# A change to a kernel

A Trainium2 kernel in Tile. Each change is traced through the code before it is run; then its result is given, and at the end why.

## The inputs

From the reference program:

~~~python
D_MODEL = 2048
BATCH = 1
SEQ = 512
DEPTH = 1
CTX_LEN = 256
GRID_W = 64
HEAD_DIM = 128
ATT_W = (3 * D_MODEL) // 4
N_Q_HEADS = ATT_W // HEAD_DIM
N_KV_HEADS = 4
Q_PER_KV = N_Q_HEADS // N_KV_HEADS
KV_W = N_KV_HEADS * HEAD_DIM
FNET_W = D_MODEL // 4
N_FNET_GROUPS = 4
FNET_GROUP = FNET_W // N_FNET_GROUPS
ROPE_THETA = 10000.0
ROPE_AXIS_DIM = HEAD_DIM // 2
ROPE_NFREQ = ROPE_AXIS_DIM // 2
Q_BLOCK = 128
EPS = 1e-6
OFF_Q = 0
OFF_K = OFF_Q + ATT_W
OFF_V = OFF_K + KV_W
OFF_ZA = OFF_V + KV_W
OFF_UB = OFF_ZA + ATT_W
OFF_ZB = OFF_UB + FNET_W
OFF_GA = OFF_ZB + FNET_W
OFF_GB = OFF_GA + D_MODEL
IN_W = OFF_GB + D_MODEL
R_ZA = 0
R_UB = OFF_UB - OFF_ZA
R_ZB = OFF_ZB - OFF_ZA
R_GA = OFF_GA - OFF_ZA
R_GB = OFF_GB - OFF_ZA
kernel_name = "hybrid_gqa_fnet_gated_dit_block"
_drawn_inputs = setup_inputs
def setup_inputs(seed: int = 0) -> dict:
    key = jax.random.key(seed)
    ks = jax.random.split(key, 16)
    f32 = jnp.float32
    nrm = lambda k, shape, s: jax.random.normal(k, shape, f32) * s
    return {
        "x": nrm(ks[0], (BATCH, SEQ, D_MODEL), 1.0),
        "c": nrm(ks[1], (BATCH, D_MODEL), 1.0),
        "ctx": nrm(ks[2], (BATCH, CTX_LEN, D_MODEL), 1.0),
        "c_ctx": nrm(ks[3], (D_MODEL,), 1.0),
        "w_ada": nrm(ks[4], (DEPTH, D_MODEL, 3 * D_MODEL), D_MODEL ** -0.5),
        "b_ada": nrm(ks[5], (DEPTH, 3 * D_MODEL), 0.01),
        "norm_g": 1.0 + nrm(ks[6], (DEPTH, D_MODEL), 0.01),
        "w_in": nrm(ks[7], (DEPTH, D_MODEL, IN_W), D_MODEL ** -0.5),
        "q_norm_g": 1.0 + nrm(ks[8], (DEPTH, HEAD_DIM), 0.01),
        "k_norm_g": 1.0 + nrm(ks[9], (DEPTH, HEAD_DIM), 0.01),
        "w_proj_a": nrm(ks[10], (DEPTH, ATT_W, D_MODEL), ATT_W ** -0.5),
        "w_proj_b": nrm(ks[11], (DEPTH, FNET_W, D_MODEL), FNET_W ** -0.5),
        "w_out": nrm(ks[12], (DEPTH, D_MODEL, D_MODEL), D_MODEL ** -0.5),
        "final_g": 1.0 + nrm(ks[13], (D_MODEL,), 0.01),
    }
def setup_inputs(seed=0):
    import zlib
    import numpy as np
    out = dict(_drawn_inputs(seed))
    spreads = {}
    factors = {'ctx': 5.043,
     'b_ada': 8.0,
     'norm_g': 8.0,
     'q_norm_g': 8.0,
     'k_norm_g': 8.0,
     'final_g': 5.567}
    for name, (base, spread) in spreads.items():
        noise = np.random.default_rng([zlib.crc32(name.encode()), seed]).standard_normal(out[name].shape)
        drawn = base * np.exp(spread * noise) if base else spread * noise
        out[name] = __import__('jax').numpy.asarray(drawn.astype(out[name].dtype))
    for name, factor in factors.items():
        out[name] = (out[name] * factor).astype(out[name].dtype)
    return out
~~~

## The kernel

This version passes the check below. Parts that the changes do not touch are left out, as marked.

~~~python
from contextlib import ExitStack
import numpy as np
import concourse.bass as bass
import concourse.tile as tile
from concourse import mybir
from concourse._compat import with_exitstack
from concourse.masks import make_identity
F32 = mybir.dt.float32
F32R = mybir.dt.float32r
ACT = mybir.ActivationFunctionType
ALU = mybir.AluOpType
AX = mybir.AxisListType
PSUM = bass.MemoryType.PSUM
DRAM = bass.MemoryType.DRAM
P = 128
D = 2048
T = 512
C = 256
KK = D // P
HD = 128
NH = 12
NKV = 4
GQ = NH // NKV
NKEY = T + C
KT = NKEY // P
EPS = 1e-6
GRID = 64
THETA = 10000.0
O_Q, O_K, O_V, O_ZA, O_UB, O_ZB, O_GA, O_GB, IN_W = 0, 1536, 2048, 2560, 4096, 4608, 5120, 7168, 9216
START = [O_UB + P * i for i in range(4)] + [O_ZB + P * i for i in range(4)]
NS = len(START)
GROUPS = [(0, 1), (1, 1), (2, 2), (4, 4), (8, 4), (12, 4)]
RAW = 4
HL, MORE_HL = 3, 2
FORMS = ("Z5", "S2", "S3", "S4")
CHAIN = ((0, 0), (0, 1), (1, 1), (1, 0))
PRODUCTS = (("P1", "A11", 0, "a"), ("Q5", "Z5", 1, "b"), ("P2", "A12", ((1, 0),), "a"), ("Q6", "S2", 2, "b"),
            ("P7", "S3", ((0, 0),), "c"), ("Q3", "S4", ((1, 1),), "b"), ("Q4", "A22", 3, "c"))
ONE_GROUP = ("P1", "Q5", "P2", "Q6", "P7", "Q3", "Q4")
OUT_GROUP = ("P1", "P2", "Q5", "Q6", "P7", "Q3", "Q4")
BY_DVE_GATES, BY_DVE_OUT = (1,), ()
KINDS = ("qz", "qz", "qz", "gate", "gate", "kv", "gate", "gate")
NQZ, KV = 3, 5
LAST = len(KINDS) - 1
CTX_FORMS = ("A11", "Z5", "A12", "A22", "S3", "S2", "S4")
def context_piece(g, name, pc):
    n = 28 * (g - NQZ) + 4 * ONE_GROUP.index(name) + pc
    if n % 2 == 0 and 0 <= n < 8:
        return "cn", n // 2
    if n % 10 == 4 and 14 <= n < 54:
        return "cr", n // 10 - 1
CHUNKS = (0, 2, 1, 3)
P7_BY_DMA = (9,)
MORE_RAWS = {"Q5": 1, "P2": 2}
BRANCH_A, BRANCH_B = (0, 1, 2, 3, 4, 5), (6, 7)
def between(g, name, pc):
    f, ready = {"P1": ("Z5", True), "Q5": ("S3", True), "P2": ("S2", pc > 1), "Q6": ("S4", False),
                "P7": ("S4", True)}.get(name, (None, True))
    return [(f, pc % 2, ready)] if f and g == 0 and (pc > 1 or name == "P2") else []
XCH = [(0, 2), (2, 2), (4, 4), (8, 4), (12, 2), (14, 2)]
def start_pieces():
    off, r = 0, []
    for kb, nk in GROUPS:
        per = 8 // nk
        new = [(kb, nk, t, min(per, NS - t)) for t in range(0, NS, per)]
        if kb == 0:
            new = [(0, 1, 0, 2), (0, 1, 2, 6)]
        for p in new:
            cols = p[1] * p[3] * P
            r.append((off, cols) + p)
            off += cols * P
    return r
@with_exitstack
def block_kernel(ctx, tc, xT, ctx_rows, ctx_toks, x, c_row, w_ss, w_gate, vecs, qkg, rope, dft_c, dft_s,
                 w_start, w_g, w_pab, w_o, final_g, out):
    nc = tc.nc
    sb = lambda name, bufs=1, side="left": ctx.enter_context(tc.tile_pool(name=name, bufs=bufs, side=side))
    def region(name, side="left", **kw):
        st = ExitStack()
        return st, st.enter_context(tc.tile_pool(name=name, bufs=1, side=side, **kw))
    const = sb("const")
    hm = sb("hm", KK)
    wp = sb("wp")
    fm = ctx.enter_context(tc.tile_pool(name="fm", bufs=1, reuse_waits="tile"))
    whole = {}
    for n, f in enumerate(("S3", "Z5")):
        for h in range(2):
            whole[f, h] = fm.tile([P, 4, 256], F32, tag=f"s{2 * n + h}", bufs=1, name=f"{f}{h}")
    dsc = ctx.enter_context(tc.tile_pool(name="dsc", bufs=1, space=DRAM))
    gs = dsc.tile([KK, P], F32, name="gs")
    k_d = dsc.tile([KT, P, 4 * P], F32, name="k_d")
    cf_d = dsc.tile([4, P, 7, 2, P], F32, name="cf_d")
    v_d = dsc.tile([NKV, P, KT, HD], F32, name="v_d")
    q_d = dsc.tile([NQZ, 4, P, 4 * P], F32, name="q_d")
    z_d = dsc.tile([NH, P, 4, HD], F32, name="z_d")
    b_d = dsc.tile([2, P, 2, T], F32, name="b_d")
    g_d = dsc.tile([2, 2, 4, P, 1024], F32, name="g_d")
    pss, ps = region("ps", None, space=PSUM)
    cnt = [0]
    def uid(s):
        cnt[0] += 1
        return f"{s}{cnt[0]}"
    turns = {}
    def slot(pool, shape, dt=F32):
        n = turns[pool] = turns.get(pool, -1) + 1
        return pool.tile([P] + list(shape), dt, tag=f"s{n % KK}", bufs=1, name=uid("s"))
    def hm_tile(shape, dt, name):
        return slot(hm, shape[1:], dt)
    def bank(shape=(P, 512)):
        return ps.tile(list(shape), F32, tag="b1", bufs=4, name=uid("pb"))
    def bank2():
        return ps.tile([P, 512], F32, tag="b2", bufs=2, name=uid("pd"))
    def bank3():
        return ps.tile([P, 512], F32, tag="b3", bufs=2, name=uid("pc"))
    def split_from(src, hi, lo):
        nc.scalar.activation(hi, src, ACT.Copy)
        return nc.vector.tensor_tensor(lo, src, hi.bitcast(F32), op=ALU.subtract)
    todo, ahead, added = [], [], []
    chain, left = [], [0] * 4
    raw_pools, hl_pools = [(wp, RAW, "raw", RAW)], [wp] * HL
    class Piece:
        def __init__(self, key, parts, cols, n, kind="wp", stage=None, pc=0, nxt=None, dst=None, off=False, plus=None):
            self.key, self.parts, self.cols, self.n, self.kind = key, parts, cols, n, kind
            self.stage, self.pc, self.nxt, self.dst = stage, pc, nxt, dst
            self.raws, self.out, self.aside, self.off, self.plus = [], None, False, off, plus
    def stream(key, src, *a, **k):
        todo.append(Piece(key, src if isinstance(src, list) else [src], *a, **k))
    def start_load():
        e = todo[0]
        if callable(e):
            if e():
                todo.pop(0)
                return True
            return False
        used = [p for a in ahead for p, _ in a.raws]
        free = [p for p in raw_pools for _ in range(p[1] - used.count(p))]
        if len(e.parts) > len(free) or e.stage == 0 and (not chain or left[e.pc]):
            return False
        todo.pop(0)
        for p, src in zip(free, e.parts):
            raw = p[0].tile([P, 1024], F32, tag=p[2], bufs=p[3], name=uid("wr"))[:, : e.cols]
            if callable(src):
                src(raw)
            else:
                nc.sync.dma_start(raw if len(src.shape) == 2 else raw.rearrange("p (i j c) -> p i j c", i=4, j=2), src)
            e.raws.append((p, raw))
        if e.plus is not None:
            nc.gpsimd.dma_start(raw, e.plus, accum_op=ALU.add)
        if e.stage == 0:
            nc.sync.dma_start(chain[e.pc], e.first)
            left[e.pc] = 1
        ahead.append(e)
        return True
    def load_turned(dst, src, g):
        for c in range(4):
            n = P * g + 32 * c
            blocks = src[:, :, n : n + 32].rearrange("t (a i) j -> i (t a) j", a=4)
            nc.sync.dma_start(dst[32 * c : 32 * c + 32].rearrange("i (u j) -> i u j", j=32), blocks)
    def load_more():
        while todo and len(ahead) < 8 + len(added) and start_load():
            pass
    class Halves:
        def __init__(self, parts):
            self.parts = parts
        def __getitem__(self, i):
            return self.parts[i[1]]
    def int_tiles(n):
        return [Halves([pairs[2 * n + k][i][:, :, 256:] for k in range(2)]) for i in range(2)]
    def hl_tiles():
        hl_pools.append(hl_pools.pop(0))
        pool = hl_pools[-1]
        if isinstance(pool, tuple):
            return [slot_tile(p, (1024,), F32R) for p in pool]
        if isinstance(pool, int):
            return int_tiles(pool)
        return [pool.tile([P, 1024], F32R, tag=t, bufs=hl_pools.count(pool), name=uid("w" + t)) for t in ("hi", "lo")]
    last_split = [None]
    def split_piece(e):
        if e.out is not None or e.kind == "raw":
            return
        raws = [r for _, r in e.raws]
        src = raws.pop(0) if e.stage is None else chain[e.pc]
        for r in raws:
            nc.vector.tensor_tensor(src, src, r, op=ALU.add)
        if e.off:
            nc.vector.tensor_tensor(src, chain[e.pc], src, op=ALU.subtract)
        hi, lo = e.dst() if e.dst else hl_tiles()
        if isinstance(hi, Halves):
            for k in range(2):
                split_from(src[:, 512 * k : 512 * k + 512].rearrange("p (a c) -> p a c", a=2), hi.parts[k], lo.parts[k])
        else:
            hi, lo = hi[:, : e.cols], lo[:, : e.cols]
            last_split[0] = split_from(src, hi, lo)
        if e.nxt is not None:
            nc.gpsimd.dma_start(chain[e.pc], e.nxt, accum_op=ALU.add)
        if e.stage == 3:
            left[e.pc] = 0
        r = lambda t: t if isinstance(t, Halves) else t.rearrange("p (n m) -> p n m", n=e.n)
        e.out = (r(hi), r(lo))
    def get(key):
        load_more()
        turn = [e for e in ahead if not e.aside]
        assert turn[0].key == key, (turn[0].key, key)
        for n, e in enumerate(turn[: len(hl_pools)]):
            if e.off and n > 2:
                break
            split_piece(e)
        load_more()
        e = turn[0]
        ahead.remove(e)
        free.extend(p[0::2] for p, _ in e.raws if p in retired)
        return e.raws[0][1] if e.kind == "raw" else e.out
    def get_aside(key):
        while not any(e.key == key for e in ahead):
            assert start_load(), key
        e = next(e for e in ahead if e.key == key)
        ahead.remove(e)
        return e.raws[0][1]
    free, retired, home = [], [], {}
    def slot_tile(p, shape, dt):
        return p[0].tile([P] + list(shape), dt, tag=p[1], bufs=1, name=uid("s"))
    def take(shape, dt=F32, pool=None):
        p = next((p for p in free if p[0] is pool), free[0])
        free.remove(p)
        t = slot_tile(p, shape, dt)
        home[id(t)] = p, t
        return t
    def give(*ts):
        free.extend(home.pop(id(t))[0] for t in ts)
    def mm3(o, ah, al, bh, bl, start, stop, cont=False):
        nc.tensor.matmul(o, ah, bh, start=start, stop=False, skip_group_check=cont)
        nc.tensor.matmul(o, ah, bl, start=False, stop=False, skip_group_check=cont)
        nc.tensor.matmul(o, al, bh, start=False, stop=stop, skip_group_check=cont)
    ident = const.tile([P, P], F32, name="ident")
    make_identity(nc, ident)
    ones = const.tile([P, P], F32, name="ones")
    nc.vector.memset(ones, 1.0)
    mhalf = const.tile([P, 16], F32, name="mhalf")
    nc.vector.memset(mhalf, -0.5)
    eps_t = const.tile([P, 1], F32, name="eps_t")
    nc.vector.memset(eps_t, EPS)
    small = const.tile([P, 6 * KK], F32, name="small")
    nc.sync.dma_start(small, vecs)
    cvt, bada, ng = small[:, : 2 * KK], small[:, 2 * KK : 5 * KK], small[:, 5 * KK :]
    bsc1 = const.tile([P, KK], F32, name="bsc1")
    nc.vector.tensor_scalar(bsc1, bada[:, KK : 2 * KK], 1.0, None, op0=ALU.add)
    shift = const.tile([P, KK, 2], F32, name="shift")
    gain = const.tile([P, KK, 2], F32, name="gain")
    gcol = const.tile([P, KK], F32, name="gcol")
    gparts = const.tile([P, 2 * KK], F32, name="gparts")
# ... lines 251 to 260 left out
    def tiles(key):
        new = [take((1024,), F32R) for _ in range(2)]
        kept.setdefault(key, []).extend(new)
        return new
    def stream_product(name, g, w, by_dve):
        what = next(p[2] for p in PRODUCTS if p[0] == name)
        for pc in range(4):
            key = (name, g, pc)
            part = lambda i: w[CHAIN[i][0], CHAIN[i][1], pc]
            if name == "P7" and g in P7_BY_DMA:
                stream(key, [part(1)], 1024, 2, pc=pc, plus=part(2))
            elif isinstance(what, tuple):
                off = name == "P7"
                stream(key, [w[a, b, pc] for a, b in what], 1024, 2, pc=pc, nxt=part(3) if off else None, off=off)
            else:
                stream(key, [part(what)] if what in by_dve else [], 1024, 2, stage=what, pc=pc,
                       nxt=part(what + 1) if what < (3 if g in P7_BY_DMA else 2) and what + 1 not in by_dve else None)
                todo[-1].first = part(0)
    flat = lambda v: v.rearrange("p t c -> p (t c)")
    def stream_keys(g):
        stream(("K", g), lambda w: load_turned(w, k_d, g), NKEY, 1, dst=lambda: tiles(g))
        stream(("V", g), flat(v_d[g]), NKEY, KT, dst=lambda: tiles(g))
    which_ctx = [0]
    def ctx_tiles():
        which_ctx[0] ^= 1
        return int_tiles(which_ctx[0])
    DONE = {"P2": (0, 0), "P7": (1, 1), "Q3": (0, 1), "Q4": (1, 0)}
    for g in range(LAST + 1):
        for name in ONE_GROUP:
# ... lines 290 to 295 left out
            for pc in range(4):
                p = context_piece(g, name, pc)
                if p:
                    src, cols = (ctx_toks[p[1]], 1024) if p[0] == "cn" else (ctx_rows[p[1]], 4 * C)
                    stream(p, src, cols, 1, "raw")
                    todo.insert(len(todo) - 4 + pc, todo.pop())
    for i in range(2):
        stream(("b", i), flat(b_d[i]), 1024, 2, dst=lambda: tiles("b"))
    for n, j in enumerate(CHUNKS):
        for pc in BRANCH_B:
            stream(("pab", j, pc), w_pab[j, pc], 1024, 2)
        if n + 1 < NKV:
            stream_keys(n + 1)
    S = {}
    for n, j in enumerate(CHUNKS):
        for pc in BRANCH_A:
            stream(("pab", j, pc), w_pab[j, pc], 1024, 2)
# ... lines 313 to 317 left out
    for name in ONE_GROUP:
        stream_product(name, 9, w_o[0], BY_DVE_OUT)
        for when, (half, c) in {"P2": [(1, (0, 0))], "P7": [(0, (0, 1)), (1, (1, 1))], "Q3": [(0, (1, 0))]}.get(name, ()):
            stream(("x", half, c), flat(x[half, c]), 1024, 1, "raw")
            if not when:
                todo.insert(len(todo) - 5, todo.pop())
    pst, ppool = region("part", "right")
    part = ppool.tile([P, NS, T], F32, name="part")
    pt = lambda i: part[:, i, :]
    pa, pap = region("pa", "right")
    xt = pap.tile([P, KK, T], F32, name="xt")
    def wada_load(kb, h):
        w = pap.tile([P, 8, 256], F32, tag="wada", bufs=4, name=uid("wa"))
        (nc.gpsimd if kb > 1 else nc.sync).dma_start(w, w_ss[kb, :, 8 * h : 8 * h + 8, :])
        return w
    for a, n in XCH:
        nc.sync.dma_start(xt[:, a : a + n, :], xT[:, a : a + n, :])
    c2 = pap.tile([P, KK, 32], F32, name="c2")
    nc.vector.memset(c2, 0.0)
    rt = pap.tile([P, 1], F32, name="rt")
    ce = pap.tile([P, 2 * KK], F32, name="ce")
    nc.scalar.activation(ce, cvt, ACT.Exp, scale=-1.0)
    nc.scalar.activation(rt, ce[:, 0:1], ACT.Sqrt)
    nc.vector.tensor_scalar(ce, ce, 1.0, None, op0=ALU.add)
    nc.vector.reciprocal(ce, ce)
    nc.vector.tensor_tensor(c2[:, :, 0:2].rearrange("p k j -> p j k"),
                            cvt.rearrange("p (j k) -> p j k", j=2),
                            ce.rearrange("p (j k) -> p j k", j=2), op=ALU.mult)
    def token_norms():
        t = hm_tile([P, 2, T], F32, name=uid("nm"))
        pick, r = t[:, 0, :].rearrange("p (t c) -> p t c", t=4), t[:, 1, :P]
        nc.gpsimd.memset(pick, 0.0)
        for t in range(4):
            nc.gpsimd.memset(pick[32 * t : 32 * t + 1, t, :], 1.0)
        acc = bank2()
        for q in range(0, KK, 2):
            two = hm_tile([P, 2, T], F32, name=uid("sq"))
            a, b = two[:, 0, :], two[:, 1, :]
            nc.scalar.activation(a, xt[:, q, :], ACT.Square)
            if q in (4, 8, 10):
                nc.vector.tensor_tensor(b, xt[:, q + 1, :], xt[:, q + 1, :], op=ALU.mult)
            else:
                nc.scalar.activation(b, xt[:, q + 1, :], ACT.Square)
            nc.vector.tensor_tensor(a, a, b, op=ALU.add)
            nc.tensor.matmul(acc, ones, a, start=q == 0, stop=q == KK - 2)
        for t in range(4):
            k = slice(32 * t, 32 * t + 32)
            nc.scalar.activation(r[k], acc[k, t * P : t * P + P], ACT.Sqrt, bias=eps_t[k, 0:1], scale=1.0 / D)
        nc.vector.reciprocal(r, r)
        return pick, r
    def spread(pick, r):
        acc = bank3()
        for t in range(4):
            nc.tensor.matmul(acc[:, t * P : t * P + P], pick[:, t, :], r, start=True, stop=True)
        return acc
    wada = {(0, h): wada_load(0, h) for h in range(2)}
    while todo and len(ahead) < 3:
        start_load()
    wada.update({(1, h): wada_load(1, h) for h in range(2)})
    def make_h(hi, lo, src, rr, kb, j):
        tmp = src
        first = nc.vector.scalar_tensor_tensor(tmp, src, gain[:, kb, j : j + 1], rr, op0=ALU.mult, op1=ALU.mult)
        nc.scalar.activation(hi, tmp, ACT.Identity, bias=shift[:, kb, j : j + 1])
        second = nc.vector.scalar_tensor_tensor(lo, tmp, shift[:, kb, j : j + 1], hi.bitcast(F32),
                                                op0=ALU.add, op1=ALU.subtract)
        return first, second
    def matvec(acc, pieces):
        kk = 0
        for w in pieces:
            for k in range(w.shape[1]):
                j = kk % 4
                nc.tensor.matmul(acc[32 * j : 32 * j + 32, :256], c2[:, kk, :], w[:, k, :],
                                 start=kk < 4, stop=kk >= KK - 4)
                kk += 1
    def columns(acc, kb):
        o = pap.tile([P, 256], F32, tag="ada_o", bufs=2, name=uid("ado"))
        nc.scalar.copy(o, acc[:, :256])
        sp = acc[:, 256:]
        for i in range(2):
            turned = nc.tensor.transpose(sp[:, P * i : P * i + P], o[:, P * i : P * i + P], ident)
        if kb == 0:
            with tc.issue_after(turned.ins):
                rx0.append(spread(*norms))
            warm(3, o)
        r = pap.tile([P, 2, 2], F32, tag="ada_r", bufs=2, name=uid("adr"))
        nc.vector.tensor_reduce(r, sp.rearrange("p (h g r) -> p h r g", h=2, g=4)[:, :, 0:2, :], axis=AX.X, op=ALU.add)
        return r
    def warm(n, src):
        for _ in range(n):
            nc.tensor.matmul(wacc[:, :256], ones, src, start=True, stop=True)
    def start_work():
        def keep(dst, acc, first):
            if first:
                nc.scalar.copy(dst, acc)
            else:
                nc.vector.tensor_tensor(dst, acc, dst, op=ALU.add)
        sums_u = [bank() for _ in range(4)]
        for p in start_pieces():
            kb, nk, t, nt = p[2:]
            if (kb, t) == (KK - 4, 4):
                yield 0
            wh, wl = get(("start", p))
            for i in range(nt):
                whole_sum = t + i < 4
                acc = sums_u[t + i] if whole_sum else bank3()
                c = slice(P * i, P * i + P)
                for k in range(nk):
                    mm3(acc, wh[:, k, c], wl[:, k, c], hhi[kb + k], hlo[kb + k],
                        k == 0 and not (whole_sum and kb), k == nk - 1, cont=whole_sum and kb > 0)
                if not whole_sum or kb + nk == KK:
                    keep(pt(t + i), acc, kb == 0 or whole_sum)
                yield 3 * nk
    def modulation(kb):
        acc = bank2()
        matvec(acc, [wada.pop((kb, h), None) or wada_load(kb, h) for h in range(2)])
        sp = columns(acc, kb)
        nc.vector.tensor_scalar(shift[:, kb, :], sp[:, 0, :], bada[:, kb : kb + 1], None, op0=ALU.add)
        nc.vector.tensor_scalar(gain[:, kb, :], sp[:, 1, :], bsc1[:, kb : kb + 1], ng[:, kb : kb + 1],
                                op0=ALU.add, op1=ALU.mult)
    wacc = bank3()
    rx = pap.tile([P, T], F32, name="rx")
    rx0 = []
    norms = token_norms()
    modulation(0)
    def form_row(j):
        a, b = xt[:, j, :], xt[:, j + 8, :]
        h, i = divmod(j, 4)
        d = pap.tile([P, 1], F32, tag="d", bufs=2, name=uid("d"))
        nc.vector.tensor_tensor(d, shift[:, j, 0:1], shift[:, j + 8, 0:1], op=ALU.subtract)
        nc.vector.tensor_tensor(whole["S3", h][:, i, :], a[:, :256], a[:, 256:], op=ALU.subtract)
        nc.vector.scalar_tensor_tensor(whole["Z5", h][:, i, :], a[:, 256:], d, b[:, 256:], op0=ALU.add, op1=ALU.subtract)
    work = start_work()
    done = 0
    for kb in range(KK):
        if kb:
            modulation(kb)
        if kb % 2 == 0:
            pairs.append([hm_tile([P, 2, T], F32R, name=uid(n)) for n in ("hh", "hl")])
        hhi[kb], hlo[kb] = (t[:, kb % 2, :] for t in pairs[-1])
        ins = make_h(hhi[kb], hlo[kb], xt[:, kb, :], rx if kb else rx0[0], kb, 0)
        if kb >= 8:
            form_row(kb - 8)
        if kb == 0:
            nc.scalar.copy(rx, rx0[0])
            split_piece(ahead[0])
            with tc.issue_after(ins[1].ins):
                for e in ahead[1:3]:
                    split_piece(e)
        full = max([k + n for k, n in GROUPS if k + n <= kb] or [0])
        owed = 24 * full
        lim = min(owed, done + 32)
        while done < lim:
            done += next(work)
    while next(work):
        pass
    pa.close()
    rp = ctx.enter_context(tc.tile_pool(name="rp", bufs=1, reuse_waits="tile"))
    chain += [rp.tile([P, 1024], F32, name=f"R{pc}") for pc in range(4)]
    raw_pools += [(rp, 1, f"raw{i}", 1) for i in range(2)]
    fn, fnp = region("fn")
    uh = fnp.tile([P, 4, T], F32R, name="uh")
    ul = fnp.tile([P, 4, T], F32R, name="ul")
    fch = fnp.tile([P, 2, 256], F32R, name="fch")
    fsq = fnp.tile([P, 2, 2, 2, T], F32R, name="fsq")
    def halves(g):
        u2 = fnp.tile([P, T], F32, tag="u2", bufs=2, name=uid("u2"))
        nc.vector.tensor_tensor(u2[:, :256], part[:, g, :256], part[:, g, 256:], op=ALU.add)
        nc.vector.tensor_tensor(u2[:, 256:], part[:, g, :256], part[:, g, 256:], op=ALU.subtract)
        split_from(u2, uh[:, g, :], ul[:, g, :])
# ... lines 487 to 494 left out
    AH = {}
    def channels(g):
        ah = fnp.tile([P, 4, 256], F32R, tag="ah", bufs=2, name=uid("ah"))
        al = fnp.tile([P, 4, 256], F32R, tag="al", bufs=2, name=uid("al"))
        for m2 in range(2):
            acc = bank()
            for i in range(2):
                mt = 2 * m2 + i
                s = slice(mt * P, (mt + 1) * P)
                mm3(acc[:, 256 * i : 256 * i + 256], uh[:, g, s], ul[:, g, s], fch[:, 0, :], fch[:, 1, :], True, True)
            split_from(acc.rearrange("p (i n) -> p i n", i=2), ah[:, 2 * m2 : 2 * m2 + 2, :], al[:, 2 * m2 : 2 * m2 + 2, :])
        AH[g] = ah, al
    def positions(g):
        ah, al = AH.pop(g)
        acc = bank()
        for e in range(2):
            o = acc[:, 256 * e : 256 * e + 256]
            n = slice(256 * e, 256 * e + 256)
            for a in range(2):
                c = slice(128 * a, 128 * a + 128)
                for r in range(2):
                    mm3(o, ah[:, 2 * e + r, c], al[:, 2 * e + r, c], fsq[:, 0, a, r, n], fsq[:, 1, a, r, n],
                        a == 0 and r == 0, a == 1 and r == 1)
        alt = lambda v: v.rearrange("p (s e) -> p e s", e=2)
        nc.vector.scalar_tensor_tensor(alt(part[:, 4 + g, :]), acc.rearrange("p (e s) -> p e s", e=2), 1.0 / 256.0,
                                       alt(part[:, 4 + g, :]), op0=ALU.mult, op1=ALU.mult)
    def gate_b(g):
        z = part[:, 4 + g, :]
        e = fnp.tile([P, T], F32, tag="sil", bufs=1, name=uid("e"))
        nc.scalar.activation(e, z, ACT.Sigmoid)
        nc.vector.tensor_tensor(z, z, e, op=ALU.mult)
# ... lines 526 to 533 left out
    for i in range(2):
        nc.gpsimd.dma_start(b_d[i], part[:, 4 + 2 * i : 6 + 2 * i, :])
    pst.close()
    pss.close()
    fm2 = ctx.enter_context(tc.tile_pool(name="fm2", bufs=1, reuse_waits="tile"))
# ... lines 539 to 542 left out
    new_ev = lambda n=3: evp.tile([P, 2, 512], F32, tag=f"ev{n}", bufs=1, name=uid("ev"))
    qzs, qzp = region("qzp", "right", reuse_waits="tile")
    psp = ctx.enter_context(tc.tile_pool(name="psp", bufs=1, space=PSUM, reuse_waits="tile"))
    last_y = [0]
    rows4 = lambda hi, lo: [(hi[:, j, :], lo[:, j, :]) for j in range(4)]
    def make_form(f, h):
        whole[f, h] = src = whole.pop(("S3" if f == "S2" else "S2", h))
        if (f, h) == ("S4", 1):
            whole[f, h] = new_ev().rearrange("p t (j c) -> p (t j) c", j=2)
        c = slice(256, 512) if f == "S2" else slice(0, 256)
        for i in range(2):
            rows = slice(2 * i, 2 * i + 2)
            a, b = (v[:, :, c].bitcast(F32) for v in pairs[4 + 2 * h + i])
            o, v = whole[f, h][:, rows, :], src[:, rows, :]
            nc.vector.tensor_tensor(o, a, v, op=ALU.add if f == "S2" else ALU.subtract)
            nc.vector.tensor_tensor(o, o, b, op=ALU.add)
    def split_form(src):
        pair_of = []
        for _ in range(2):
            i = turn_fm[0] % KK if turn_fm[0] < KK else (2, 3, 0, 1)[turn_fm[0] % 4]
            turn_fm[0] += 1
            pair_of.append(slot_tile((fms[i], f"s{i}"), (4, 256), F32R))
        hi, lo = pair_of
        split_from(src, hi, lo)
        return rows4(hi, lo)
    def pair(tag, skip=0):
        if tag == "y":
            last_y[0] += 1 + skip
            return psp.tile([P, 2, 512], F32, tag=f"y{last_y[0] % 2}", bufs=1, name=uid(tag))
        return psp.tile([P, 2, 512], F32, tag=tag, bufs=2, name=uid(tag))
# ... lines 573 to 576 left out
    def job():
        if late:
            late.pop(0)()
        if jobs:
            jobs.pop(0)()
    class Banks:
        def __init__(self, tag="x"):
            self.b = [pair(tag) for _ in range(2)]
        def __getitem__(self, i):
            return self.b[i[1]][i[0], 0, i[2]]
    class Group:
        def __init__(self, g, forms, new, done, tags, last=None):
            self.g, self.forms, self.new, self.done, self.tags, self.last = g, forms, new, done, tags, last
            self.acc, self.V, self.more = {}, None, None
        def mm(self, a, form, j, t, w, start, stop, cont=False):
            s = slice(t * P, (t + 1) * P)
            ah, al = self.forms[form][j]
            mm3(a[:, t, :], ah[:, s], al[:, s], w[0][:, j % 2, :], w[1][:, j % 2, :],
                start, stop, cont)
        def run(self, name):
            form, which = next((f, c) for n, f, _, c in PRODUCTS if n == name)
            start = which not in self.acc
            if start:
                self.acc[which] = Banks(self.tags[which]) if (self.g, which) in ((8, "b"), (9, "c")) else pair(self.tags[which])
            a = self.acc[which]
            if name == "Q4" and self.last:
                return self.finish(a, form)
            if self.more:
                self.more.begin(name)
            for pc in range(4):
                w = get((name, self.g, pc))
                order = [(k, t) for k in range(2) for t in range(2)]
                if self.g == 8 and (name, pc) in (("Q5", 3), ("Q6", 0)):
                    order = [(k, t) for t in range(2) for k in range(2)]
                for k, t in order:
                    self.mm(a, form, 2 * pc + k, t, w, start and pc == 0 and k == 0,
                            pc == 3 and k == 1, cont=not start)
                if self.more:
                    self.more.products(name, which, pc, w, start)
# ... lines 616 to 625 left out
            def sub(o, x, y):
                for t in by if a in (x, y) else [slice(None)]:
                    nc.vector.tensor_tensor(o[:, t], x[:, t, :], y[:, t, :], op=ALU.subtract)
            if name == "P1":
                self.X = self.new(0)
                nc.scalar.copy(self.X, a)
            elif name == "Q5":
                self.Y = self.new(1)
                for t in by:
                    nc.scalar.copy(self.Y[:, t], a[:, t, :])
            elif name == "P2":
                self.done(0, 0, a, None)
            elif name == "Q6":
                self.V = self.new(2)
                sub(self.V, a, self.X)
                sub(self.Y, self.V, self.Y)
            elif name == "P7" and self.last:
                sub(self.V, self.V, a)
                self.done(1, 1, self.V, self.V)
            elif name == "P7":
                sub(self.V, self.V, a)
                self.done(1, 1, self.V, self.V)
            elif name == "Q3":
                if not self.last:
                    sub(self.X, a, self.X)
                self.done(0, 1, a if self.last else self.X, self.X)
            elif name == "Q4":
                sub(self.Y, a, self.Y)
                self.done(1, 0, self.Y, self.Y)
            if self.more:
                self.more.end(name, which)
        def finish(self, a, form):
            w = []
            for t in range(2):
                for j in range(8):
                    if len(w) <= j // 2:
                        w.append(get(("Q4", self.g, j // 2)))
                        job()
                        job()
                    self.mm(a, form, j, t, w[j // 2], False, j == 7, cont=True)
                self.last(self.Y, a, t)
    def gate_done(half, c, v, t):
        t = new_ev(2) if t is None else t
        g = KINDS[: group.g].count("gate")
        nc.scalar.activation(t, v, ACT.Sigmoid)
        nc.scalar.dma_start(g_d[g // 2, half, 2 * (g % 2) + c], t.rearrange("p t c -> p (t c)"))
    for f in FORMS:
        forms[f] = [None] * 8
    qr = qzp.tile([P, 2048], F32, name="qr")
    new_q = lambda: qr[:, :1024].rearrange("p (a h d) -> p a h d", a=2, h=4)
    turning = qr[:, 1024:].rearrange("p (a t d) -> p a t d", a=2, t=4)
    def load_rotations(rows):
        nc.scalar.dma_start(turning, rope)
        nc.scalar.dma_start(new_q()[:, 0, 0:2, :], rows)
    def rotations(factor):
        r, gq = turning, new_q()[:, 0, 0:2, :]
        for a in range(2):
            nc.vector.scalar_tensor_tensor(r[:, a], r[:, a], factor,
                                           gq[:, None, a, :].broadcast_to([P, 4, HD]), op0=ALU.mult, op1=ALU.mult)
    sums, stats = small[:, :32], gain.rearrange("p k j -> p (k j)")
    def root_of(ss, n=HD):
        nc.gpsimd.tensor_scalar(ss, ss, 1.0 / n, EPS, op0=ALU.mult, op1=ALU.add)
        nc.gpsimd.tensor_tensor(ss, ss, mhalf[:, : ss.shape[-1]], op=ALU.pow)
    qss = [small[:, 32:48], small[:, 48:64], small[:, 80:96]]
    def rotated(half, v, t2, ss, scaled, store):
        v = v.rearrange("p t (h d) -> p t h d", h=4)
        r, shape = new_q(), lambda w: w.rearrange("p t (h d) -> p t h d", h=4)
        r5 = lambda w: w.rearrange("p h (a f j) -> p h a f j", a=2, f=2)
        box = []
        def squares(b):
            if not b:
                box.append(shape(t2()))
            for h in range(4):
                nc.scalar.activation(box[0][:, b, h, :], v[:, b, h, :], ACT.Square,
                                     accum_out=ss[:, 4 * b + h : 4 * b + h + 1])
        def turn_by(b):
            cosb, sinb = (turning[:, i, 2 * half + b, None, :].broadcast_to([P, 4, HD]) for i in range(2))
            nc.vector.tensor_tensor(r[:, b], v[:, b], cosb, op=ALU.mult)
            for f in range(2):
                nc.vector.tensor_tensor(r5(box[0][:, b])[:, :, :, f, :], r5(v[:, b])[:, :, :, 1 - f, :],
                                        r5(sinb)[:, :, :, f, :], op=ALU.mult)
        def join():
            root_of(ss)
            nc.vector.tensor_tensor(box[0], r, box[0], op=ALU.add)
            if scaled:
                nc.vector.tensor_tensor(box[0], box[0],
                                        ss.rearrange("p (t h) -> p t h", t=2)[:, :, :, None].broadcast_to([P, 2, 4, HD]),
                                        op=ALU.mult)
        def end():
            nc.vector.transpose(r.rearrange("p t h d -> p (t h d)"), box[0].rearrange("p t h d -> p (t h d)"))
            for b in range(2):
                store(2 * half + b, r[:, b])
        def first(b):
            squares(b)
            turn_by(b)
# ... lines 721 to 726 left out
    def qz_done(half, c, v, t):
        if c:
            e = pair("x" if half else "y")
            nc.scalar.activation(e, v, ACT.Tanh, scale=0.5)
            nc.vector.scalar_tensor_tensor(v, e, 1.0, v, op0=ALU.add, op1=ALU.mult)
            r = v.rearrange("p t (h d) -> p t h d", h=4)
            for b in range(2):
                nc.scalar.dma_start(z_d[4 * group.g : 4 * group.g + 4, :, 2 * half + b, :].rearrange("h p d -> p h d"), r[:, b])
        else:
            to = q_d[group.g]
            rotated(half, v, lambda: pair("y"), qss[group.g][:, 8 * half : 8 * half + 8], False,
                    lambda t, r: nc.scalar.dma_start(to[t].rearrange("p (h d) -> p h d", h=4), r))
    by_group = lambda v: v.rearrange("g p d -> p g d")
    def kv_done(half, c, v, t):
        if c:
            r = v.rearrange("p t (g d) -> p t g d", g=4)
            for b in range(2):
                nc.scalar.dma_start(by_group(v_d[:, :, 2 * half + b, :]), r[:, b])
        else:
            rotated(half, v, lambda: pair("y", 1) if half else pair("x"), sums[:, 8 * half : 8 * half + 8], True,
                    lambda t, r: nc.scalar.dma_start(k_d[t].rearrange("p (h d) -> p h d", h=4), r))
    class Context:
        def __init__(self):
            self.acc, self.e = pair("y"), flat(new_ev())
            self.X, self.Y = self.e[:, :512], self.e[:, 512:]
            t = rp.tile([P, 1024], F32, tag="raw1", bufs=1, name="cxe")
            self.V, self.K = t[:, :512], t[:, 512:]
        def begin(self, name):
            self.f = get(("cf", name))
            if name == "Q5":
                nc.sync.dma_start(self.K.rearrange("p (h d) -> p h d", h=4), qkg[:, 2:3, :].broadcast_to([P, 4, HD]))
        def products(self, name, which, pc, w, start):
            a = self.acc[:, 1 if which == "b" else 0, :]
            for k in range(2):
                j = 2 * pc + k
                fh, fl = (f.parts[j // 4][:, j % 4 // 2, P * (j % 2) : P * (j % 2) + P] for f in self.f)
                mm3(a, fh, fl, w[0][:, k, :], w[1][:, k, :], start and pc == 0 and k == 0, pc == 3 and k == 1,
                    cont=not start)
# ... lines 765 to 785 left out
        def values(self, b, v):
            nc.scalar.dma_start(by_group(v_d[:, :, 4 + b, :]), v.rearrange("p (g d) -> p g d", g=4))
        def keys(self, b, v):
            ss = sums[:, 16 + 4 * b : 20 + 4 * b]
            for h in range(4):
                s = slice(P * h, P * h + P)
                nc.scalar.activation(self.V[:, s], v[:, s], ACT.Square, accum_out=ss[:, h : h + 1])
            root_of(ss)
            nc.vector.tensor_tensor(self.V, v, self.K, op=ALU.mult)
            by_head = lambda w: w.rearrange("p (h d) -> p h d", h=4)
            nc.vector.tensor_tensor(by_head(v), by_head(self.V), ss[:, :, None].broadcast_to([P, 4, HD]), op=ALU.mult)
            nc.vector.transpose(self.V, v)
            nc.scalar.dma_start(k_d[4 + b], self.V)
    cparts = qr[:, :1792].rearrange("p (f j c) -> p f j c", f=7, j=2)
    crs, diag = qr[:, 1792:], qr[:, :256].rearrange("p (b c) -> p b c", b=2)
    def context_squares(i, raw):
        nc.scalar.activation(raw, raw, ACT.Square, accum_out=sums[:, i : i + 1])
    def context_norm():
        ss = sums[:, 4:6]
        nc.vector.tensor_tensor(ss, sums[:, 0:4:2], sums[:, 1:4:2], op=ALU.add)
        root_of(ss, D)
        for b in range(2):
            nc.vector.tensor_scalar(diag[:, b, :], ident, ss[:, b : b + 1], None, op0=ALU.mult)
    def context_spread():
        acc = pair("y")[:, 0, :C]
        for b in range(2):
            nc.tensor.matmul(acc[:, b * P : b * P + P], ones, diag[:, b, :], start=True, stop=True)
        nc.scalar.copy(crs, acc)
    def context_row(i, raw):
        t, raw = cparts, raw.rearrange("p (b s c) -> p b s c", b=4, s=2)
        a11, a21, a12, a22, s3, s2, s4 = (t[:, f] for f in range(7))
# ... lines 817 to 821 left out
        nc.vector.tensor_tensor(s3, a11, a21, op=ALU.subtract)
# ... lines 823 to 834 left out
    def load_row(half):
        row = crow[half] = take((1024,)) if half else rp.tile([P, 1024], F32, tag="raw1", bufs=1, name=uid("crow"))
        nc.gpsimd.dma_start(row, c_row[:, 1024 * half : 1024 * half + 1024].broadcast_to([P, 1024]))
    def silu_of_row(half):
        e, row = take((1024,)), crow[half]
        nc.scalar.activation(e, row, ACT.Tanh, scale=0.5)
        nc.vector.scalar_tensor_tensor(row, e, 1.0, row, op0=ALU.add, op1=ALU.mult)
        give(e)
    def ask_gate(q):
        todo.insert(0, Piece(("gate", q), [w_gate[q]], 1024, 1, "raw"))
        todo[0].aside = True
    def use_gate(q):
        w = get_aside(("gate", q))
        with tc.issue_after(last_split[0].ins):
            nc.vector.scalar_tensor_tensor(w, w, 0.5, crow[q // KK], op0=ALU.mult, op1=ALU.mult,
                                           accum_out=gparts[:, q : q + 1])
    qz, qs, kv = {}, {}, {}
    def load_head(h):
        qz[h] = take((2, T))
        nc.gpsimd.dma_start(qz[h][:, 1, :], flat(z_d[h]))
        load_turned(qz[h][:, 0, :], q_d[h // 4], h % 4)
    def get_keys(g):
        keys = get(("K", g))
        kv[g] = tuple(w[:, 0, :] for w in keys) + get(("V", g))
    def split_queries(h):
        qs[h] = take((2, T), F32R)
        split_from(qz[h][:, 0, :], qs[h][:, 0, :], qs[h][:, 1, :])
# ... lines 862 to 936 left out
    def fill(n):
        for _ in range(n):
            next(fl, None)
    probs, pts, branch = {}, {}, {}
    NSTEP = 4 * NH
# ... lines 942 to 957 left out
    def divide(i):
        h, t = divmod(i, 4)
        z = qz[h][:, 1, t * P : t * P + P]
        r = stats[:, 4 * (i % 4) + 2 : 4 * (i % 4) + 3]
        nc.vector.reciprocal(r, stats[:, 4 * (i % 4) + 1 : 4 * (i % 4) + 2])
        nc.vector.tensor_scalar(z, z, r, None, op0=ALU.mult)
    def turn(i):
        p = probs.pop(i)
        tp = flat(psp.tile([P, 2, 512], F32, tag=f"y{turned_y}", bufs=1, name=uid("tp")))
        for k in range(KT):
            nc.tensor.transpose(tp[:, k * P : (k + 1) * P], p[:, k * P : (k + 1) * P], ident)
        if i % 2 == 0:
            pts[i // 2] = [atp.tile([P, KT, 256], F32R, tag=n, bufs=2, name=uid(n)) for n in ("pth", "ptl")]
        c = slice((i % 2) * P, (i % 2) * P + P)
        split_from(tp[:, :NKEY].rearrange("p (k q) -> p k q", k=KT), *(w[:, :, c] for w in pts[i // 2]))
        give(p)
# ... lines 974 to 996 left out
    def products(j, accs):
        for pc in BRANCH_A:
            wh, wl = get(("pab", j, pc))
            sh, sl = S[pc]
            for t in range(4):
                s = slice(t * P, (t + 1) * P)
                for k in range(2):
                    mm3(accs[t // 2][:, t % 2, :], sh[:, k, s], sl[:, k, s], wh[:, k, :], wl[:, k, :],
                        pc == 0 and k == 0, pc == BRANCH_A[-1] and k == 1)
                yield pc, t
# ... lines 1007 to 1041 left out
    gp = ctx.enter_context(tc.tile_pool(name="gp", bufs=1, side="right", reuse_waits="tile"))
    free += [(gp, f"s{i}") for i in range(6)]
    def load_gate(which, half, j):
        t = take((2, 512), pool=gp)
        nc.gpsimd.dma_start(t, g_d[which, half, j].rearrange("p (t c) -> p t c", t=2))
        return t
# ... lines 1048 to 1051 left out
    def turn_merged(j, i, tag):
        tp = pair(tag)
        for b in range(2):
            for t in range(4):
                c = slice((2 * i + b) * P, (2 * i + b + 1) * P)
                nc.tensor.transpose(tp[:, b, t * P : (t + 1) * P], merged[j, t // 2][:, t % 2, c], ident)
        if i == 0:
            raws[j] = [take((4, 256)) for _ in range(2)]
        else:
            give(*(merged[j, h] for h in range(2) if id(merged[j, h]) in home))
        for h in range(2):
            nc.scalar.copy(raws[j][h][:, 2 * i : 2 * i + 2, :], tp[:, :, 256 * h : 256 * h + 256])
# ... lines 1064 to 1084 left out
    def form_job(name, h):
        return lambda: form(name, h)
# ... lines 1087 to 1139 left out
    def load_rows(g):
        for l, src in ((gates, gs.rearrange("(o k) p -> o (k p)", o=1)), (fgs, final_g)):
            l[g] = take((2, 512))
            nc.gpsimd.dma_start(l[g], src[:, 1024 * g : 1024 * g + 1024].broadcast_to([P, 1024]))
    row = lambda l, j: l[j // 2][:, j % 2, None, :].broadcast_to([P, 2, 512])
    ssq = const.tile([P, 4, 5], F32, name="ssq")
# ... lines 1146 to 1148 left out
    def squares_of(v, t, i):
        nc.scalar.activation(squared[:, : v.shape[-1]], v, ACT.Square, accum_out=ssq[:, t, i : i + 1])
    def finish_chunk(half, j):
        t = o[half, j]
        for i in range(2):
            squares_of(t[:, i, :], 2 * half + i, j)
        nc.vector.tensor_tensor(t, t, row(fgs, j), op=ALU.mult)
    def prepare(t, half, j):
        o[half, j] = t
        nc.vector.tensor_tensor(t, t, row(gates, j), op=ALU.mult)
        nc.vector.tensor_tensor(t, get_x(half, j), t, op=ALU.subtract)
# ... lines 1160 to 1177 left out
    def get_x(half, j):
        return get(("x", half, j)).rearrange("p (t c) -> p t c", t=2)
    def rms(t):
        r = const.tile([P, 2], F32, tag="r", bufs=4, name=uid("r"))
        nc.vector.tensor_reduce(r[:, 0:1], ssq[:, t, :], axis=AX.X, op=ALU.add)
        nc.scalar.activation(r[:, 1:2], r[:, 0:1], ACT.Sqrt, bias=eps_t[:, 0:1], scale=1.0 / D)
        nc.vector.reciprocal(r[:, 1:2], r[:, 1:2])
        return r[:, 1:2]
    def store(t, j, q=None):
        (q or nc.sync).dma_start(out[t * P : (t + 1) * P, 512 * j : 512 * j + 512], o[t // 2, j][:, t % 2, :])
    def scale_early(t):
        r = rms(t)
        for j in (2, 3, 0, 1):
            v = o[0, j][:, t, :]
            if j == 1:
                nc.vector.scalar_tensor_tensor(v, v, r, fgs[0][:, 1, :], op0=ALU.mult, op1=ALU.mult)
            elif j == 2:
                nc.vector.tensor_scalar(v, v, r, None, op0=ALU.mult)
            else:
                nc.scalar.mul(v, v, r)
            store(t, j)
    class Rms:
        def __init__(self, t):
            self.t, self.r = t, const.tile([P, 2], F32, tag="r", bufs=4, name=uid("r"))
        def add(self):
            nc.vector.tensor_reduce(self.r[:, 0:1], ssq[:, self.t, :], axis=AX.X, op=ALU.add)
        def root(self):
            nc.scalar.activation(self.r[:, 1:2], self.r[:, 0:1], ACT.Sqrt, bias=eps_t[:, 0:1], scale=1.0 / D)
        def turn(self):
            nc.vector.reciprocal(self.r[:, 1:2], self.r[:, 1:2])
        def scale(self, j, act=False, q=None):
            v, r = o[1, j][:, self.t - 2, :], self.r[:, 1:2]
            if j == 0:
                nc.vector.scalar_tensor_tensor(v, v, r, fgs[0][:, 0, :], op0=ALU.mult, op1=ALU.mult)
            elif act:
                nc.scalar.mul(v, v, r)
            else:
                nc.vector.tensor_scalar(v, v, r, None, op0=ALU.mult)
            store(self.t, j, q)
# ... lines 1217 to 1221 left out
        def weigh(c):
            nc.vector.tensor_tensor(tmp[:, c], a[:, t, c], gates[0][:, 0, c], op=ALU.mult)
        def add(c, i):
            nc.vector.tensor_tensor(Y[:, t, c], tmp[:, c], Y[:, t, c], op=ALU.add)
            squares_of(Y[:, t, c], 2 + t, i)
# ... lines 1227 to 1251 left out
    def free_form(name):
        for h in range(2):
            give(*held.pop((name, h)))
# ... lines 1255 to 1259 left out
    def more_raws(n):
        for _ in range(n):
            p = free.pop(0)
            added.append(p[:1] + (1,) + p[1:] + (1,))
        raw_pools.extend(added[-n:])
# ... lines 1265 to 1295 left out
def _layout(x, c, ctx, c_ctx, w_ada, b_ada, norm_g, w_in, q_norm_g, k_norm_g, w_proj_a, w_proj_b, w_out, final_g):
    A = lambda v: np.ascontiguousarray(v)
# ... lines 1298 to 1314 left out
    rows = np.stack([g[0], sw(g[0]), g[1], sw(g[1])])
# ... lines 1316 to 1322 left out
    def chunks(w):
        w = w.reshape(8, 2, P, -1, 512).transpose(3, 0, 2, 1, 4)
        return w.reshape(w.shape[0], 8, P, 1024)
# ... lines 1326 to 1333 left out
def kernel(**inputs):
    import concourse.bacc as bacc
    from concourse.bass_utils import run_bass_kernel_spmd
    arrays = _layout(**inputs)
    nc = bacc.Bacc("TRN2", target_bir_lowering=False, num_devices=1, dynamic_dma_scratch_size=4096)
    aps = {k: nc.dram_tensor(f"in_{k}", v.shape, mybir.dt.from_np(v.dtype), kind="ExternalInput").ap()
           for k, v in arrays.items()}
    out = nc.dram_tensor("out_y", (T, D), F32, kind="ExternalOutput").ap()
    with tile.TileContext(nc) as tc:
        block_kernel(tc, **aps, out=out)
    r = run_bass_kernel_spmd(nc, [{f"in_{k}": v for k, v in arrays.items()}], core_ids=[0])
    return r.results[0]["out_y"].reshape(1, T, D)
~~~

## The check

Each version is built for the chip and then run in the instruction-level simulator with its race detector on. The run must end, and the outputs must be finite and agree with the reference within bounds. A version can fail by a data race, a semaphore race, a deadlock, NaN or inf, wrong values, a read of memory that it has not written, or a refusal by the build. The simulator fills memory that was never written with NaN and refuses most reads of bytes that still belong to an earlier tile. Tile gives a tile its slot at its first write; tiles of one tag take their slots in the order in which the code first writes them, while other ready work may be reordered; a deadlock over slots is found when the kernel is built. The race detector takes semaphore waits and drains, with what follows from them, as order. Queue order serves between TensorE's matmuls and transposes, except in the row-tile case below; on another engine it does not order a compute instruction's write after an earlier compute instruction's read, whatever the distance. It also counts as data races, when nothing orders them, two engines on one PSUM bank and 32-partition quadrant, reads included; two matmuls from different row tiles of one tiling mode into one bank and quadrant; and two Pool instructions in which different Q7 cores both read or both write the same 16 partitions, the cores being counted from each operand's start partition. A wait on an engine's compute instruction covers its earlier compute instructions. Most reads of SBUF or PSUM bytes last written under another tensor's name are refused, padding included.

## Change 1, to the kernel above

~~~diff
--- before.py
+++ after.py
@@ -29,7 +29,7 @@
 O_Q, O_K, O_V, O_ZA, O_UB, O_ZB, O_GA, O_GB, IN_W = 0, 1536, 2048, 2560, 4096, 4608, 5120, 7168, 9216
 START = [O_UB + P * i for i in range(4)] + [O_ZB + P * i for i in range(4)]
 NS = len(START)
-GROUPS = [(0, 1), (1, 1), (2, 2), (4, 4), (8, 4), (12, 4)]
+GROUPS = [(0, 1), (1, 1), (2, 1), (3, 1), (4, 2), (6, 2), (8, 4), (12, 2), (14, 2)]
 RAW = 4
 HL, MORE_HL = 3, 2
 FORMS = ("Z5", "S2", "S3", "S4")
@@ -57,12 +57,14 @@
     f, ready = {"P1": ("Z5", True), "Q5": ("S3", True), "P2": ("S2", pc > 1), "Q6": ("S4", False),
                 "P7": ("S4", True)}.get(name, (None, True))
     return [(f, pc % 2, ready)] if f and g == 0 and (pc > 1 or name == "P2") else []
+ROOMS = {2: ("s1", "s2", "s3", "s4"), **{kb: ("s5", "s6", "s7", "s8") for kb in (3, 6, 9)}}
 XCH = [(0, 2), (2, 2), (4, 4), (8, 4), (12, 2), (14, 2)]
 def start_pieces():
     off, r = 0, []
     for kb, nk in GROUPS:
-        per = 8 // nk
-        new = [(kb, nk, t, min(per, NS - t)) for t in range(0, NS, per)]
+        new = [(kb, nk, t, 8 // nk) for t in range(0, NS, 8 // nk)]
+        if nk == 4:
+            new[:2] = [(kb, 2, 0, 4), (kb + 2, 2, 0, 4)]
         if kb == 0:
             new = [(0, 1, 0, 2), (0, 1, 2, 6)]
         for p in new:
@@ -327,9 +329,18 @@
     pa, pap = region("pa", "right")
     xt = pap.tile([P, KK, T], F32, name="xt")
     def wada_load(kb, h):
-        w = pap.tile([P, 8, 256], F32, tag="wada", bufs=4, name=uid("wa"))
-        (nc.gpsimd if kb > 1 else nc.sync).dma_start(w, w_ss[kb, :, 8 * h : 8 * h + 8, :])
+        q = nc.gpsimd if kb > 5 else nc.sync
+        if kb in ROOMS:
+            w = hm.tile([P, 4, 256], F32, tag=ROOMS[kb][h], bufs=1, name=uid("wq"))
+            q.dma_start(w, w_ss[kb, :, 4 * h : 4 * h + 4, :])
+        else:
+            w = pap.tile([P, 8, 256], F32, tag="wada", bufs=4, name=uid("wa"))
+            q.dma_start(w, w_ss[kb, :, 8 * h : 8 * h + 8, :])
         return w
+    def wada_loads(kb):
+        for h in range(4 if kb in ROOMS else 2):
+            if (kb, h) not in wada:
+                wada[kb, h] = wada_load(kb, h)
     for a, n in XCH:
         nc.sync.dma_start(xt[:, a : a + n, :], xT[:, a : a + n, :])
     c2 = pap.tile([P, KK, 32], F32, name="c2")
@@ -371,9 +382,10 @@
             nc.tensor.matmul(acc[:, t * P : t * P + P], pick[:, t, :], r, start=True, stop=True)
         return acc
     wada = {(0, h): wada_load(0, h) for h in range(2)}
-    while todo and len(ahead) < 3:
+    while len(ahead) < 2:
         start_load()
-    wada.update({(1, h): wada_load(1, h) for h in range(2)})
+    wada_loads(1)
+    start_load()
     def make_h(hi, lo, src, rr, kb, j):
         tmp = src
         first = nc.vector.scalar_tensor_tensor(tmp, src, gain[:, kb, j : j + 1], rr, op0=ALU.mult, op1=ALU.mult)
@@ -381,14 +393,13 @@
         second = nc.vector.scalar_tensor_tensor(lo, tmp, shift[:, kb, j : j + 1], hi.bitcast(F32),
                                                 op0=ALU.add, op1=ALU.subtract)
         return first, second
-    def matvec(acc, pieces):
-        kk = 0
-        for w in pieces:
-            for k in range(w.shape[1]):
-                j = kk % 4
-                nc.tensor.matmul(acc[32 * j : 32 * j + 32, :256], c2[:, kk, :], w[:, k, :],
-                                 start=kk < 4, stop=kk >= KK - 4)
-                kk += 1
+    def matvec(acc, pieces, kb):
+        rows = [w[:, k, :] for w in pieces for k in range(w.shape[1])]
+        order = list(range(KK)) if kb < 2 else list(range(KK))[::-1]
+        for n, kk in enumerate(order):
+            j = kk % 4
+            nc.tensor.matmul(acc[32 * j : 32 * j + 32, :256], c2[:, kk, :], rows[kk],
+                             start=n < 4, stop=n >= KK - 4)
     def columns(acc, kb):
         o = pap.tile([P, 256], F32, tag="ada_o", bufs=2, name=uid("ado"))
         nc.scalar.copy(o, acc[:, :256])
@@ -429,7 +440,8 @@
                 yield 3 * nk
     def modulation(kb):
         acc = bank2()
-        matvec(acc, [wada.pop((kb, h), None) or wada_load(kb, h) for h in range(2)])
+        wada_loads(kb)
+        matvec(acc, [wada[kb, h] for h in range(4) if (kb, h) in wada], kb)
         sp = columns(acc, kb)
         nc.vector.tensor_scalar(shift[:, kb, :], sp[:, 0, :], bada[:, kb : kb + 1], None, op0=ALU.add)
         nc.vector.tensor_scalar(gain[:, kb, :], sp[:, 1, :], bsc1[:, kb : kb + 1], ng[:, kb : kb + 1],
@@ -438,6 +450,9 @@
     rx = pap.tile([P, T], F32, name="rx")
     rx0 = []
     norms = token_norms()
+    wada_loads(2)
+    start_load()
+    wada_loads(3)
     modulation(0)
     def form_row(j):
         a, b = xt[:, j, :], xt[:, j + 8, :]
@@ -463,11 +478,17 @@
             with tc.issue_after(ins[1].ins):
                 for e in ahead[1:3]:
                     split_piece(e)
-        full = max([k + n for k, n in GROUPS if k + n <= kb] or [0])
-        owed = 24 * full
-        lim = min(owed, done + 32)
+        owed = 0
+        for p in start_pieces():
+            if p[2] + p[3] > kb:
+                break
+            owed += 3 * p[3] * p[5]
+        lim = min(owed, done + (32 if kb < 12 else 24))
         while done < lim:
             done += next(work)
+            if kb == 1 and (4, 0) not in wada:
+                wada_loads(4)
+                wada_loads(5)
     while next(work):
         pass
     pa.close()
~~~

### Trace

1. The hunks, in order.
   - `GROUPS`: nine groups, so the pieces of the first projection change.
   - `ROOMS`: hm tags s1..s4 for kb 2, s5..s8 for kb 3, 6, 9. `start_pieces`: an nk 4 group has its first two pieces replaced.
   - `wada_load` / `wada_loads`: quarter tiles [P, 4, 256] in hm, and the sync queue up to kb 5.
   - Prologue: two raw loads, kb 1 weights, then a third raw load.
   - `matvec`: reversed order from kb 2. `modulation`: keys are kept, not popped.
   - After `token_norms`: kb 2, one raw load, kb 3.
   - Main loop: new `owed`, `lim`, and early loads of kb 4 and 5.

2. Do the pieces cover each (kb, t) once? kb 0 gives (0,1,0,2) and (0,1,2,6). kb 1, 2 and 3 each give (kb,1,0,8). kb 4 and 6 give (kb,2,0,4) and (kb,2,4,4). For (8,4) the list starts as t = 0, 2, 4, 6 with nt 2. `new[:2]` becomes (8,2,0,4) and (10,2,0,4), leaving (8,4,4,2) and (8,4,6,2). Columns 0..3 get rows 8..11 and columns 4..7 get rows 8..11. kb 12 and 14 give two pieces each. Every piece from kb 1 on is 1024 columns, which fits the raw tile. Coverage is exact.

3. Does accumulation in the u banks survive the new pieces? `start` is `k == 0 and not (whole_sum and kb)`, so only kb 0 starts each of the four `sums_u` banks. (8,2,0,4), (10,2,0,4) and the rest continue with start False. `keep` for t < 4 fires when `kb + nk == KK`, now only at (14,2,0,4). For t >= 4, each piece uses a fresh `bank3` with its own start, kb 0 copies, and later pieces add. Arithmetic is intact.

4. Can work run ahead of the rows it reads, or consume the `yield 0` in the wrong loop? The second must not happen, since `while next(work)` needs that zero. Values of `done` by kb:
   - kb 0: 0. kb 1: 24. kb 2: 48. kb 3: 72. kb 4 and 5: 96.
   - kb 6: owed 144, lim 128, sixes reach 132. kb 7: 144.
   - kb 8: owed 192, lim 176, reaches 180. kb 9: 192.
   - kb 10: 216, after (8,2,0,4). kb 11: 216.
   - kb 12: owed 288, lim 240, reaches 240, after (10,2,0,4).
   - kb 13: lim 264, twelves reach 264. kb 14: owed 336, lim 288, reaches 288.
   - kb 15: lim 312, four sixes of (12,2,0,4) reach exactly 312.

   `done` never passes `owed`, so every piece reads `hhi` rows already made. The next piece is (12,2,4,4), which matches `(kb, t) == (KK - 4, 4)`. Its zero is the first value taken by `while next(work)`. The loop ends properly.

5. What remains after that zero? Formerly it was only z columns 4..7 of rows 12..15. Now it is (12,2,4,4), (14,2,0,4) and (14,2,4,4), so columns 0..3 of `part` are written after `pa.close()`. `halves(g)` reads `part[:, g, :]`, and `channels` asks for `bank()` with all four b1 banks still held by `sums_u`. A call of `halves` before (14,2,0,4) has run would read unwritten bytes. The draining lies in lines left out (487 to 494 or 526 to 533). The rows themselves survive the close: the `pairs` live in hm, and the weights in wp. This place stays open, with no printed line against it.

6. Do the hm rooms collide? Among the printed callers, `token_norms` takes s0 for pick and r, then s1..s8 for its eight squares tiles. The pairs follow: s9,s10; s11,s12; s13,s14; s15,s0; s1,s2 at kb 8; s3,s4 at kb 10; s5,s6 at kb 12; s7,s8 at kb 14. kb 2's quarters enter s1..s4 after the squares and are read at `modulation(2)`, before kb 8. kb 3, 6 and 9 follow one another in s5..s8, the last read at `modulation(9)` before kb 12. Every first write in code order comes after the previous tile's last reader, so Tile's release waits point backwards. Each tile is 4 KiB, equal to [P, 2, T] F32, and each quarter is written whole under its own name.

7. Is the wada tag able to block? bufs is 4: kb 0 takes two and kb 1 takes two. kb 4 and 5 are requested after the first `next(work)` at kb == 1, when `matvec` for kb 0 and 1 has already been emitted. kb 7 reuses kb 4's slots after `modulation(4)`. kb 8, 10 and later continue the same way. The waits of the kb 2..5 loads on the sync queue are on squares matmuls and matvecs whose inputs were queued on sync earlier. No cycle forms through these loads.

8. Are raw loads and splits still in step? `ahead` holds two, then three, then four pieces, equal to RAW. At kb 0 `ahead[0]` and `ahead[1:3]` are split into three hi/lo sets, equal to HL. The fourth waits. `get` then splits only `turn[:3]` and finds the first already split.

9. Is reversed `matvec` legal? The order 15..0 gives the first four values of j as 3, 2, 1, 0. Each quadrant gets one start and its last matmul carries stop. The Trainium skill's PSUM page makes the `first_mm` clear a matter of bank × written quadrants, so starts on 32-partition outputs do not clear each other. `rows` has 16 entries either way: 2 × 8 or 4 × 4. `wada[kb, h] for h in range(4) if (kb, h) in wada` keeps h ascending, and the keys match kk.

10. Are the queue changes safe? Moving kb 2..5 to sync is a plain fp32 load without cast or accumulate, which the skill's DMA page allows on HWDGE. Ordering to the matvec comes from Tile's semaphore on the tile.

11. Weighing. Steps 2 to 4 and 6 to 10 close with numbers. The riskiest new access is the late write of u columns of `part`, whose order against `halves` is in unseen lines. The only printed support is that `work` stops at the same marker with its operands still allocated. No fault follows from the printed lines, so the forecast is a pass, with unwritten `part` as the chief alternative.

Verdict before the run: it passes the check (chance of passing: 64 in 100).

### Result

The version read memory that it had not written, or went out of bounds.

~~~text
RuntimeError: Attempt to read data for sbuf tensor part_106 (id: 20) accessed memory that's uninitialized
~~~

## Trying a fix

Step 5 found it: the message's `part` is read likely by `halves` before (14,2,0,4) first writes columns 0..3, because the marker `(KK - 4, 4)` now precedes that piece. The zero must come before the last group's z columns, where all u sums are kept.

~~~diff
--- before.py
+++ after.py
@@ -426,5 +426,5 @@
         for p in start_pieces():
             kb, nk, t, nt = p[2:]
-            if (kb, t) == (KK - 4, 4):
+            if kb + nk == KK and t == 4:
                 yield 0
             wh, wl = get(("start", p))
~~~

After kb 15 `done` is 312, so `while next(work)` now runs (12,2,4,4) and (14,2,0,4), keeps all four u columns and then meets the zero. Only (14,2,4,4) remains: four yields of one column each, the same number as before the change. The main loop still never meets the zero. The remaining risk is a second fault in the left-out drain, or a race among the hm rooms, that the unwritten read hid; the unchanged yield count makes the first unlikely. Chance of passing: 86 in 100.

The patched version was refused by the build.

~~~text
AssertionError: (('dfts', 0), ('start', (1703936, 1024, 12, 2, 4, 4)))
  line 1364, in kernel: block_kernel(tc, **aps, out=out)
  line 492, in block_kernel: while next(work):
  line 430, in start_work: wh, wl = get(("start", p))
  line 205, in get: assert turn[0].key == key, (turn[0].key, key)
~~~

### A second try, on top of the first

The first patch fell short: the cause stands, but moving only the marker breaks the stream order. At line 492 the loop asks for start (1703936, 1024, 12, 2, 4, 4) while `turn[0]` is `('dfts', 0)`. A left-out line likely queues `dfts` ahead of the piece with kb 12 and t 4, so every u piece must precede that one in `start_pieces`. Splitting the tail into groups (12,2) and (14,2) puts (14,2,0,4) behind it. With one group (12,4), the change's own `nk == 4` rule yields (12,2,0,4), (14,2,0,4), (12,4,4,2), (12,4,6,2): u columns finish first, and offsets follow the same list. Editing `GROUPS` mends queue and consumer together, whereas another marker move would mend only the consumer. The patched marker still picks (12,4,4,2).

~~~diff
--- before.py
+++ after.py
@@ -30,5 +30,5 @@
 START = [O_UB + P * i for i in range(4)] + [O_ZB + P * i for i in range(4)]
 NS = len(START)
-GROUPS = [(0, 1), (1, 1), (2, 1), (3, 1), (4, 2), (6, 2), (8, 4), (12, 2), (14, 2)]
+GROUPS = [(0, 1), (1, 1), (2, 1), (3, 1), (4, 2), (6, 2), (8, 4), (12, 4)]
 RAW = 4
 HL, MORE_HL = 3, 2
~~~

At kb 14 and 15 `owed` is 312, since (14,2,0,4) waits for 16 rows; `done` goes 288, then 312. The closing loop runs (14,2,0,4), keeps the u columns and meets the zero before (12,4,4,2). The two pieces left, and their four yields of 12, equal those of the passing kernel, so the left-out drain should fit. Each piece is still 1024 columns. The remaining risk is a race in the hm rooms or in left-out layout code. Chance of passing: 91 in 100.

The patched version passed the check.

The run confirms the order of `GROUPS` and the second try's guess at the left-out `dfts` line; that `halves` is the reader stays likely, since its calls are in left-out lines, and the patched version was not run on a chip. It cures the fault and gives up the split (12,2), (14,2) for columns 4 to 7 alone: columns 0 to 3 still come as (12,2,0,4) and (14,2,0,4). The first try's marker is now redundant: both forms pick (12,4,4,2). "Each piece is still 1024 columns" is false at kb 0: 256 and 768.

## Why change 1 failed

The rule comes from `start_work` and `get`: what the code after the pause reads before it resumes the generator far enough to store it must be stored before `yield 0`, and pieces that are not set aside must be taken in the order in which they stand in `todo`. In the original kernel pieces t = 0 and t = 2 of (12,4) preceded t = 4. A chip would be harmed (not run): the read would take whatever bytes SBUF held, and the sums would arrive too late.

The trace in hindsight. Step 5 reached the right place and step 11 let it go. Step 5 ended "This place stays open, with no printed line against it". Step 11 turned that into a pass, which needs (14,2,0,4) run before `halves`, though it named unwritten `part` as the chief alternative.

The printed code spoke against that. A generator drained at once would need no `yield 0`; the marker exists so that what follows it can run beside later work, and in the kernel before the change only columns 4 to 7 followed it. Step 3 had already noted that `keep` for t < 4 fires "only at (14,2,0,4)", and step 4 that the zero precedes (12,2,4,4). Together they show that the marker's meaning, u columns complete, was broken.

Of the marker, step 4 checked only that it was met in the right loop, not what had been stored by then. Its running counts of `done`, recounted, are right. The patched version restores that meaning through the order of the pieces.

To carry over. When a change regroups the pieces of a generator that pauses at a marker, list what has been stored by that marker before and after the change, and compare it with what the code after the pause reads before it resumes the generator for the rest.
